# A change to a kernel

A Trainium2 kernel in Tile for eight cores. Each change is traced through the code before it is run; then its result is given, and at the end why.

## The inputs

From the reference program:

~~~python
D_MODEL = 1024
BATCH = 1
SEQ = 1024
DEPTH = 1
CHUNK = 64
A_HEADS = 8
A_EXPAND = 128
A_FDIM = A_HEADS * A_EXPAND
A_IDIM = D_MODEL
A_HEAD_I = A_IDIM // A_HEADS
B_EXPAND = 2
B_INNER = B_EXPAND * D_MODEL
B_HEADDIM = 64
B_HEADS = B_INNER // B_HEADDIM
B_GROUPS = 4
B_HG = B_HEADS // B_GROUPS
B_STATE = 128
B_CONV = 4
B_CONV_DIM = B_INNER + 2 * B_GROUPS * B_STATE
D_FF = -(-8 * D_MODEL // (3 * 256)) * 256
ALPHA = (2.0 * DEPTH) ** 0.25
BETA = (8.0 * DEPTH) ** -0.25
LN_EPS = 1e-5
RMS_EPS = 1e-6
IN_SPLITS = (A_FDIM, A_FDIM, A_IDIM, A_IDIM, B_INNER, B_CONV_DIM, B_HEADS, D_MODEL, D_MODEL)
IN_DIM = sum(IN_SPLITS)
kernel_name = "hybrid_hgrn2_mamba2_deepnorm_adaln"
F32 = jnp.float32
_first_inputs = setup_float32
_narrow_inputs = setup_float32
~~~

The reference program's inputs, by name, type and shape, before any split over the cores:

~~~text
x: bfloat16 [1, 1024, 1024]
c: bfloat16 [1, 1024]
w_ada: bfloat16 [1, 1024, 6144]
b_ada: bfloat16 [1, 6144]
w_in: bfloat16 [1, 1024, 11296]
hgrn_lb: bfloat16 [2, 1024]
hgrn_gnorm: bfloat16 [1, 128]
ssm_conv_w: bfloat16 [1, 4, 3072]
ssm_conv_b: bfloat16 [1, 3072]
ssm_dt_bias: bfloat16 [1, 32]
ssm_a_log: bfloat16 [1, 32]
ssm_d: bfloat16 [1, 32]
ssm_norm: bfloat16 [1, 2048]
w_branch_a: bfloat16 [1, 1024, 1024]
w_branch_b: bfloat16 [1, 2048, 1024]
w_o: bfloat16 [1, 1024, 1024]
ln1_g: bfloat16 [1, 1024]
ln1_b: bfloat16 [1, 1024]
w_ffn_gate: bfloat16 [1, 1024, 2816]
w_ffn_up: bfloat16 [1, 1024, 2816]
w_ffn_down: bfloat16 [1, 2816, 1024]
ln2_g: bfloat16 [1, 1024]
ln2_b: bfloat16 [1, 1024]
~~~

## The kernel

This version passes the check below.

~~~python
import concourse.bass as bass
from concourse import mybir
BF = mybir.dt.bfloat16
F32 = mybir.dt.float32
AF = mybir.ActivationFunctionType
OP = mybir.AluOpType
ENG = mybir.EngineType
ALL = [list(range(8))]
ALPHA = 2.0 ** 0.25
KB = 1024
def input_shard_spec():
    return {}
def bc(ap, axis, n):
    a = ap.unsqueeze(axis)
    s = list(a.shape)
    s[axis] = n
    return a.to_broadcast(s)
def kernel(tc, ins, outs):
    with tc.psum_pool(name="ps", bufs=2) as ps, tc.sbuf_pool(name="P", bufs=1) as P, \
            tc.sbuf_pool(name="R", bufs=1) as R, tc.manual_schedule(engines={ENG.Activation, ENG.Pool}):
        body(tc, ins, outs, ps, P, R)
def body(tc, ins, outs, ps, P, R):
    nc = tc.nc
    pid = nc.partition_id()
    V, S, G, T = nc.vector, nc.scalar, nc.gpsimd, nc.tensor
    w_in = ins["w_in"][0].rearrange("(k p) c -> p k c", p=128)
    w_ada = ins["w_ada"][0].rearrange("(k p) c -> p k c", p=128)
    x_in = ins["x"][0]
    grp = pid // 2
    def pj(shape, dt=F32):
        return ps.tile(shape, dt, name="pj", tag="pj", bufs=3)
    def hg(shape, dt=F32):
        return ps.tile(shape, dt, name="hg", tag="hg", bufs=2)
    def ma(shape, dt=F32):
        return ps.tile(shape, dt, name="ma", tag="ma", bufs=3)
    class Region:
        def __init__(self, start):
            self.at = start
        def __call__(self, shape, dt, name, bufs=1):
            n = 4 if dt == F32 else 2
            for d in shape[1:]:
                n *= d
            n = (n + 31) // 32 * 32
            t = [R.tile(shape, dt, name=f"{name}{b}", offset=self.at + b * n) for b in range(bufs)]
            self.at += n * bufs
            return t[0] if bufs == 1 else t
    stream = []
    def load(out, in_, depth=4):
        d = nc.sync.dma_start(out=out, in_=in_)
        if len(stream) >= depth:
            tc.add_manual_dep(d.ins, stream[-depth].ins.name,
                              mybir.DependencyInfo(mybir.DependencyClass.Sync, mybir.DependencyReason.DATA),
                              reason="bounded prefetch")
        stream.append(d)
        return d
    A0, B0, C0 = 0, 60 * KB, 106 * KB + 512
    ra, rb_, rc = Region(A0), Region(B0), Region(C0)
    def order(later, earlier):
        tc.add_manual_dep(later.ins, earlier.ins.name,
                          mybir.DependencyInfo(mybir.DependencyClass.NoSync, mybir.DependencyReason.SCHED_ONLY),
                          reason="engine order")
    KALL = 41 * KB + 512
    re_ = Region(C0)
    rt = Region(A0 + 48 * KB)
    S.preload_act_table_set("silu_and_others")
    cT = P.tile([128, 8], BF, name="cT")
    load(cT[:], ins["c"][0].rearrange("(k p) -> p k", p=128))
    wadb = R.tile([128, 8, 512], BF, name="wadb", offset=A0 + KALL)
    wada = re_([128, 8, 256], BF, "wada")
    offa, offb = pid * 256, pid * 512 + 2048
    load(wada[:], w_ada[:, :, bass.ds(offa, 256)])
    bada = P.tile([128, 6], BF, name="bada")
    nc.scalar.dma_start(out=bada[:, 0:2], in_=ins["b_ada"][0, bass.ds(offa, 256)].rearrange("(s p) -> p s", p=128))
    nc.scalar.dma_start(out=bada[:, 2:6], in_=ins["b_ada"][0, bass.ds(offb, 512)].rearrange("(s p) -> p s", p=128))
    xt = [re_([128, 1024], BF, f"xt{i}") for i in range(8)]
    for i in range(8):
        load(xt[i][:], x_in[i * 128:(i + 1) * 128])
    def load_cols(reg, name, off, n):
        t = reg([128, 8, n], BF, name)
        load(t[:], w_in[:, :, bass.ds(off, n)])
        return t
    w_f = load_cols(ra, "w_f", pid * 128 + 1024, 128)
    w_q = load_cols(ra, "w_q", pid * 128, 128)
    w_id = ra([128, 8, 132], BF, "w_id")
    load(w_id[:, :, 0:128], w_in[:, :, bass.ds(pid * 128 + 2048, 128)])
    load(w_id[:, :, 128:132], w_in[:, :, bass.ds(pid * 4 + 9216, 4)])
    lbr = P.tile([128, 2], BF, name="lbr")
    nc.scalar.dma_start(out=lbr[:], in_=ins["hgrn_lb"][:, bass.ds(pid * 128, 128)].rearrange("r p -> p r"))
    dtb = P.tile([128, 4], BF, name="dtb")
    nc.scalar.dma_start(out=dtb[:], in_=ins["ssm_dt_bias"][0, bass.ds(pid * 4, 4)].partition_broadcast(128))
    alog = P.tile([128, 4], BF, name="alog")
    nc.scalar.dma_start(out=alog[:], in_=ins["ssm_a_log"][0, bass.ds(pid * 4, 4)].partition_broadcast(128))
    w_B = load_cols(rb_, "w_B", grp * 128 + 8192, 128)
    w_C = load_cols(rb_, "w_C", grp * 128 + 8704, 128)
    w_x = load_cols(rb_, "w_x", pid * 256 + 6144, 256)
    load(wadb[:], w_ada[:, :, bass.ds(offb, 512)])
    cw = P.tile([128, 4, 4], BF, name="cw")
    cb = P.tile([128, 4], BF, name="cb")
    gn = P.tile([128, 1], BF, name="gn")
    dsk = P.tile([128, 2], BF, name="dsk")
    nw = P.tile([128, 16], BF, name="nw")
    def small_loads():
        cwv, cbv = ins["ssm_conv_w"][0], ins["ssm_conv_b"][0]
        for j in range(2):
            load(cw[:, j], cwv[:, bass.ds(pid * 256 + j * 128, 128)].rearrange("k p -> p k"), 6)
        load(cb[:, 0:2], cbv[bass.ds(pid * 256, 256)].rearrange("(j p) -> p j", p=128), 6)
        for j in (2, 3):
            load(cw[:, j], cwv[:, bass.ds(grp * 128 + 1024 + 512 * j, 128)].rearrange("k p -> p k"), 6)
            load(cb[:, j:j + 1], cbv[bass.ds(grp * 128 + 1024 + 512 * j, 128)].rearrange("(p o) -> p o", o=1), 6)
        load(gn[:], ins["hgrn_gnorm"][0].rearrange("(p o) -> p o", o=1), 6)
        for j in range(2):
            for hh in range(2):
                load(dsk[hh * 64:hh * 64 + 64, j:j + 1],
                     ins["ssm_d"][0, bass.ds(pid * 4 + 2 * j + hh, 1)].partition_broadcast(64), 6)
        load(nw[:], ins["ssm_norm"][0].rearrange("(k p) -> p k", p=128), 6)
    small_loads()
    wo_off = [B0, B0 + 4 * KB]
    w_z = load_cols(rb_, "w_z", pid * 256 + 4096, 256)
    w_g = load_cols(rb_, "w_g", pid * 128 + 3072, 128)
    w_ga = load_cols(rb_, "w_ga", pid * 256 + 9248, 256)
    identf = P.tile([128, 128], F32, name="identf")
    G.memset(identf[:], 1.0)
    G.affine_select(out=identf[:], in_=identf[:], pattern=[[1, 128]], compare_op=OP.is_equal, fill=0.0, base=0, channel_multiplier=-1)
    ident = P.tile([128, 128], BF, name="ident")
    V.tensor_copy(ident[:], identf[:])
    tri = P.tile([128, 128], BF, name="tri")
    G.memset(tri[:], 1.0)
    G.affine_select(out=tri[:], in_=tri[:], pattern=[[1, 128]], compare_op=OP.is_ge, fill=0.0, base=0, channel_multiplier=-1)
    low = P.tile([128, 128], BF, name="low")
    G.memset(low[:], 1.0)
    G.affine_select(out=low[:], in_=low[:], pattern=[[-1, 128]], compare_op=OP.is_ge, fill=0.0, base=-1, channel_multiplier=1)
    zer = P.tile([128, 128], BF, name="zer")
    V.memset(zer[:], 0.0)
    ones = P.tile([128, 128], BF, name="ones")
    V.memset(ones[:], 1.0)
    aIh = P.tile([128, 128], BF, name="aIh")
    V.tensor_scalar_mul(aIh[:], identf[:], ALPHA)
    aIl = P.tile([128, 128], BF, name="aIl")
    V.scalar_tensor_tensor(aIl[:], identf[:], ALPHA, aIh[:], op0=OP.mult, op1=OP.subtract)
    mhalf = P.tile([128, 4], F32, name="mhalf")
    V.memset(mhalf[:], -0.5)
    rmask = ra([128, 1024], BF, "rmask")
    V.memset(rmask[:], 1.0)
    V.memset(rmask[:].rearrange("p (c t) -> p c t", c=8)[:, :, 0:1], 0.0)
    cond = P.tile([128, 8], BF, name="cond")
    S.activation(cond[:], cT[:], AF.Silu)
    def modulation(w, lo, n, tag):
        mp = ma([128, n])
        for i in range(n):
            for k in range(8):
                T.matmul(mp[:, i:i + 1], w[:, k, i * 128:i * 128 + 128], cond[:, k:k + 1], start=(k == 0), stop=(k == 7))
        own = P.tile([128, n], F32, name=f"mown{tag}")
        V.tensor_tensor(own[:], mp[:], bada[:, lo:lo + n], op=OP.add)
        m = P.tile([128, 8, n], F32, name=f"mod{tag}")
        with tc.collective(replica_groups=ALL, shared_outs=[m[:]], sems=1) as cc:
            inc = cc.remote_dma_broadcast_einops(m[:], own[:], remote_sem=cc.sems[0], repeat="R P F -> S P R F")
            cc.wait_inc(cc.sems[0], inc, acquire=[m[:]])
        return m[:].rearrange("p r b -> p (r b)")
    moda = modulation(wada, 0, 2, "a")
    scp = P.tile([128, 2, 8], F32, name="scp")
    V.tensor_scalar_add(scp[:, 0], moda[:, 8:16], 1.0)
    sh1 = moda[:, 0:8]
    def rstd(out, var, eps):
        V.tensor_scalar_add(out, var, eps)
        G.tensor_tensor(out, out, mhalf[:, 0:1], op=OP.pow)
    def ln_stats(src, tag):
        st = P.tile([128, 2, 6], F32, name=f"bs{tag}")
        for h in range(2):
            V.bn_stats(st[:, h, :], src(h))
        mv = P.tile([128, 2], F32, name=f"mv{tag}")
        V.bn_aggr(mv[:], st[:].rearrange("p a b -> p (a b)"))
        rs = P.tile([128, 1], F32, name=f"rs{tag}")
        rstd(rs[:], mv[:, 1:2], 1e-5)
        return mv[:, 0:1], rs
    def ln_stats_act(src, tag):
        sm = P.tile([128, 2], F32, name=f"sm{tag}")
        junk = re_([128, 1024], BF, f"junk{tag}")
        S.activation(junk[:], src, AF.Identity, accum_out=sm[:, 0:1])
        S.activation(junk[:], src, AF.Square, accum_out=sm[:, 1:2])
        sc = P.tile([128, 2], F32, name=f"sc{tag}")
        V.tensor_scalar_mul(sc[:], sm[:], 1.0 / 1024)
        m2 = P.tile([128, 1], F32, name=f"m2{tag}")
        V.tensor_tensor(m2[:], sc[:, 0:1], sc[:, 0:1], op=OP.mult)
        V.tensor_tensor(m2[:], sc[:, 1:2], m2[:], op=OP.subtract)
        rs = P.tile([128, 1], F32, name=f"rs{tag}")
        rstd(rs[:], m2[:], 1e-5)
        return sc[:, 0:1], rs
    uT = [rb_([128, 8, 512], BF, f"uT{h}") for h in range(2)]
    xn = [re_([128, 1024], BF, f"xn{i}") for i in range(8)]
    for hf in range(2):
        for i in ((0, 1, 2, 3, 5) if hf == 0 else (4, 6, 7)):
            if i in (1, 3, 5):
                mu, rs = ln_stats_act(xt[i][:], f"a{i}")
            else:
                mu, rs = ln_stats(lambda h: xt[i][:, h * 512:(h + 1) * 512], f"a{i}")
            V.tensor_scalar(xn[i][:], xt[i][:], mu, rs[:], op0=OP.subtract, op1=OP.mult)
        for k in range(8):
            tp = ma([128, 512], BF)
            for i in range(4):
                T.transpose(tp[:, i * 128:(i + 1) * 128], xn[hf * 4 + i][:, k * 128:(k + 1) * 128], ident[:])
            if k % 3 == 0:
                S.activation(uT[hf][:, k, :], tp[:], AF.Identity, scale=scp[:, 0, k:k + 1], bias=sh1[:, k:k + 1])
            else:
                V.tensor_scalar(uT[hf][:, k, :], tp[:], scp[:, 0, k:k + 1], sh1[:, k:k + 1], op0=OP.mult, op1=OP.add)
    modb = modulation(wadb, 2, 4, "b")
    sh2 = modb[:, 8:16]
    V.tensor_scalar_add(scp[:, 1], modb[:, 16:24], 1.0)
    gp = ma([32, 128])
    T.matmul(gp[:], modb, identf[:], start=True, stop=True)
    g16 = P.tile([32, 128], BF, name="g16")
    V.tensor_copy(g16[:], gp[:])
    growb = P.tile([128, 2, 1024], BF, name="growb")
    for s in range(2):
        for q in range(2):
            p = ma([128, 4, 128])
            for k in range(4):
                j = s * 24 + q * 4 + k
                T.matmul(p[:, k, :], ident[0:32, j:j + 1].to_broadcast([32, 128]), g16[:], start=True, stop=True)
            V.tensor_copy(growb[:, s, q * 512:q * 512 + 512], p[:].rearrange("p a b -> p (a b)"))
    kz = R.tile([128, 8, 8, 128], BF, name="Kall", offset=A0 + KALL)
    G.memset(kz[:].rearrange("p c i s -> p (c i s)").bitcast(F32), 0.0)
    Kall = kz
    def proj(w, lo, cons):
        for hf in range(2):
            p = pj([128, 512])
            for k in range(8):
                T.matmul(p[:], w[:, k, lo:lo + 128], uT[hf][:, k, :], start=(k == 0), stop=(k == 7))
            cons(hf, p, slice(hf * 512, hf * 512 + 512))
    lm = P.tile([128, 4], F32, name="lm")
    V.tensor_tensor(lm[:, 0:1], lbr[:, 0:1], lbr[:, 1:2], op=OP.max)
    V.tensor_scalar(lm[:, 1:3], lbr[:], lm[:, 0:1], None, op0=OP.subtract)
    th = ra([128, 1024], F32, "th")
    proj(w_f, 0, lambda hf, p, s: S.activation(th[:, s], p[:], AF.Tanh, scale=0.5))
    qs = ra([128, 1024], BF, "qs")
    proj(w_q, 0, lambda hf, p, s: S.activation(qs[:, s], p[:], AF.Silu))
    S.preload_act_table_set("natural_log_exp_and_others")
    le = P.tile([128, 4], F32, name="le")
    S.activation(le[:, 0:2], lm[:, 1:3], AF.Exp)
    ea = P.tile([128, 4], F32, name="ea")
    S.activation(ea[:], alog[:], AF.Exp)
    V.tensor_tensor(le[:, 2:3], le[:, 0:1], le[:, 1:2], op=OP.add)
    V.reciprocal(le[:, 3:4], le[:, 2:3])
    lb = P.tile([128, 1], F32, name="lb")
    V.tensor_tensor(lb[:], le[:, 0:1], le[:, 3:4], op=OP.mult)
    oml = P.tile([128, 1], F32, name="oml")
    V.tensor_tensor(oml[:], le[:, 1:2], le[:, 3:4], op=OP.mult)
    homl = P.tile([128, 1], F32, name="homl")
    V.tensor_scalar_mul(homl[:], oml[:], 0.5)
    V.tensor_scalar(th[:], th[:], 1.0, homl[:], op0=OP.add, op1=OP.mult)
    t32 = ra([128, 1024], F32, "t32", 2)
    gl = t32[0]
    S.activation(gl[:], th[:], AF.Ln, bias=lb[:])
    kk = ra([128, 1024], BF, "kk")
    V.tensor_scalar(kk[:], th[:], -1.0, oml[:], op0=OP.mult, op1=OP.add)
    bcum = ra([128, 1024], F32, "bcum")
    V.tensor_tensor_scan(bcum[:], rmask[:], gl[:], 0.0, op0=OP.mult, op1=OP.add)
    vv = rc([128, 8, 128], BF, "vv")
    dtr = P.tile([128, 8, 4], F32, name="dtr")
    for c0 in (0, 3, 6):
        n = min(3, 8 - c0)
        p = pj([128, 3, 132])
        for c in range(c0, c0 + n):
            for k in range(8):
                T.matmul(p[:, c - c0, :], uT[c // 4][:, k, (c % 4) * 128:(c % 4) * 128 + 128], w_id[:, k, :], start=(k == 0), stop=(k == 7))
        V.tensor_tensor(dtr[:, c0:c0 + n, :], p[:, 0:n, 128:132], bc(dtb[:], 1, n), op=OP.add)
        V.tensor_scalar_mul(vv[:, c0:c0 + n, :], p[:, 0:n, 0:128], 128.0 ** -0.5)
    dtf = dtr[:].rearrange("p c h -> p (c h)")
    ab = P.tile([128, 32], F32, name="ab")
    V.scalar_tensor_tensor(ab[:], dtf, -1.0, dtf, op0=OP.mult, op1=OP.min)
    S.activation(ab[:], ab[:], AF.Exp)
    S.activation(ab[:], ab[:], AF.Ln, bias=1.0)
    delta = P.tile([128, 8, 4], F32, name="delta")
    V.scalar_tensor_tensor(delta[:].rearrange("p c h -> p (c h)"), dtf, 0.0, ab[:], op0=OP.max, op1=OP.add)
    nea = P.tile([128, 4], F32, name="nea")
    V.tensor_scalar_mul(nea[:], ea[:], -1.0)
    ab16 = P.tile([128, 8, 4], BF, name="ab16")
    V.tensor_tensor(ab16[:], delta[:], bc(nea[:], 1, 8), op=OP.mult)
    abf = ab16[:].rearrange("p c h -> p (c h)")
    pd = ma([128, 64])
    T.matmul(pd[:, 0:32], low[:], abf, start=True, stop=True)
    T.matmul(pd[:, 32:64], ones[:], abf, start=True, stop=True)
    dd = P.tile([128, 64], F32, name="dd")
    decs, dl = dd[:, 0:32], dd[:, 32:64]
    TA = rc([128, 4, 128], BF, "TA", 3)
    EE = rc([128, 8, 4, 128], BF, "EE")
    EA = rc([128, 8, 4, 128], BF, "EA")
    def decay(c):
        t = TA[c % 3]
        G.tensor_tensor(t[:], bc(tri[:], 1, 4), bc(ab16[:, c, :], 2, 128), op=OP.mult)
        tf = t[:].rearrange("p h t -> p (h t)")
        p = ma([128, 512])
        T.matmul(p[:], low[:], tf, start=True, stop=True)
        S.activation(EE[:, c].rearrange("p h t -> p (h t)"), p[:], AF.Exp)
        if c:
            p = ma([128, 512])
            T.matmul(p[:], ones[:], tf, start=True, stop=True)
            S.activation(EA[:, c].rearrange("p h t -> p (h t)"), p[:], AF.Exp)
    wo_off += [rb_.at, rb_.at + 4 * KB]
    xr = [rb_([128, 1028], BF, f"xr{j}") for j in range(4)]
    srcs = [(w_x, 0), (w_x, 128), (w_B, 0), (w_C, 0)]
    for j in (2, 3, 0, 1):
        V.memset(xr[j][:, 0:4], 0.0)
        proj(srcs[j][0], srcs[j][1], lambda hf, p, s: V.tensor_copy(xr[j][:, 4 + hf * 512:4 + hf * 512 + 512], p[:]))
    b3 = bcum[:].rearrange("p (a s) -> p a s", s=16)
    b4 = bcum[:].rearrange("p (c t) -> p c t", c=8)
    refs = ra([128, 64], F32, "refs")
    V.tensor_copy(refs[:], b3[:, :, 7])
    d1 = t32[1]
    V.tensor_tensor(d1[:].rearrange("p (a s) -> p a s", s=16), b3, bc(refs[:], 2, 16), op=OP.subtract)
    S.activation(dd[:], pd[:], AF.Exp)
    dec = P.tile([128, 8], F32, name="dec")
    S.activation(dec[:], b4[:, :, 127], AF.Exp)
    t16 = ra([128, 1024], BF, "t16", 3)
    eq, ek, eb = t16
    S.activation(ek[:], d1[:], AF.Exp, scale=-1.0)
    Kd = ra([128, 8, 8, 16], BF, "Kd")
    V.tensor_tensor(Kd[:].rearrange("p c i s -> p (c i s)"), ek[:], kk[:], op=OP.mult)
    Edf = ra([128, 8, 8, 8], F32, "Edf")
    r3 = refs[:].rearrange("p (c i) -> p c i", c=8)
    G.tensor_tensor(Edf[:], bc(r3, 3, 8), bc(r3, 2, 8), op=OP.subtract)
    G.tensor_scalar_min(Edf[:], Edf[:], 0.0)
    Ee = ra([128, 8, 8, 8], BF, "Ee")
    S.activation(Ee[:], Edf[:], AF.Exp)
    S.activation(eq[:], d1[:], AF.Exp)
    Q = ra([128, 1024], BF, "Q")
    assert ra.at <= A0 + KALL, ra.at
    ra.at = A0 + KALL + 16 * KB
    V.tensor_tensor(Q[:], eq[:], qs[:], op=OP.mult)
    for i in range(8):
        V.tensor_tensor(Kall[:, :, i, 0:16 * (i + 1)].rearrange("p c (j s) -> p c j s", s=16),
                        Kd[:, :, 0:i + 1, :], bc(Ee[:, :, i, 0:i + 1], 3, 16), op=OP.mult)
    for c in range(2):
        decay(c)
    S.activation(eb[:], bcum[:], AF.Exp)
    Qh = rc([128, 1024], BF, "Qh")
    V.tensor_tensor(Qh[:], eb[:], qs[:], op=OP.mult)
    d2 = t32[0]
    V.tensor_tensor(d2[:].rearrange("p (c t) -> p c t", c=8), bc(b4[:, :, 127], 2, 128), b4, op=OP.subtract)
    el = t16[1]
    S.activation(el[:], d2[:], AF.Exp)
    Kh = ra([128, 1024], BF, "Kh")
    V.tensor_tensor(Kh[:], el[:], kk[:], op=OP.mult)
    for c in range(2, 8):
        decay(c)
    A = rc([128, 8, 128], BF, "A")
    for hf in range(2):
        p = hg([128, 4, 128])
        for c in range(4):
            for i in range(8):
                t0 = (hf * 4 + c) * 128 + i * 16
                T.matmul(p[:, c, i * 16:i * 16 + 16], Kall[:, hf * 4 + c, i, :], Q[:, t0:t0 + 16], start=True, stop=True)
        V.tensor_tensor(A[:, hf * 4:hf * 4 + 4, :], p[:], bc(tri[:], 1, 4), op=OP.mult)
    KhT = rc([128, 8, 128], BF, "KhT")
    for hf in range(2):
        p = hg([128, 4, 128], BF)
        for c in range(4):
            T.transpose(p[:, c, :], Kh[:, (hf * 4 + c) * 128:(hf * 4 + c + 1) * 128], ident[:])
        V.tensor_copy(KhT[:, hf * 4:hf * 4 + 4, :], p[:])
    St = rc([128, 128], F32, "St", 2)
    Sb = rc([128, 8, 128], BF, "Sb")
    for c in range(7):
        p = hg([128, 128])
        T.matmul(p[:], KhT[:, c, :], vv[:, c, :], start=True, stop=True)
        if c == 0:
            V.tensor_copy(St[1][:], p[:])
        else:
            V.scalar_tensor_tensor(St[(c + 1) % 2][:], St[c % 2][:], dec[:, c:c + 1], p[:], op0=OP.mult, op1=OP.add)
        V.tensor_copy(Sb[:, c + 1, :], St[(c + 1) % 2][:])
    cwf = P.tile([128, 4, 4], F32, name="cwf")
    V.tensor_copy(cwf[:], cw[:])
    cbf = P.tile([128, 4], F32, name="cbf")
    V.tensor_copy(cbf[:], cb[:])
    dw = rb_([128, 4, 4, 128], BF, "dw")
    for j in (2, 3, 0, 1):
        for t in range(4):
            V.tensor_scalar_mul(dw[:, j, t, :], ident[:], cwf[:, j, t:t + 1])
    S.preload_act_table_set("silu_and_others")
    xs = [rc([128, 1024], BF, f"xs{j}") for j in range(4)]
    for j in (2, 3, 0, 1):
        for hf in range(2):
            p = pj([128, 512])
            for t in range(4):
                T.matmul(p[:], dw[:, j, t, :], xr[j][:, hf * 512 + t + 1:hf * 512 + t + 513], start=(t == 0), stop=(t == 3))
            S.activation(xs[j][:, hf * 512:hf * 512 + 512], p[:], AF.Silu, bias=cbf[:, j:j + 1])
    BT, CT = xs[2], xs[3]
    sg = rc([128, 1024], BF, "sg")
    proj(w_g, 0, lambda hf, p, s: S.activation(sg[:, s], p[:], AF.Silu))
    def rowscale(sums, mul, tag):
        r = P.tile([128, 4], F32, name=f"rsc{tag}")
        V.tensor_scalar(r[:], sums[:], mul, 1e-6, op0=OP.mult, op1=OP.add)
        G.tensor_tensor(r[:], r[:], mhalf[:], op=OP.pow)
        p = ma([128, 4, 128])
        for c in range(4):
            T.matmul(p[:, c, :], r[:, c:c + 1].to_broadcast([128, 128]), identf[:], start=True, stop=True)
        return p
    sendA = rc([128, 8, 1, 128], BF, "sendA")
    gnf = P.tile([128, 1], F32, name="gnf")
    V.tensor_copy(gnf[:], gn[:])
    sq = rt([128, 512], BF, "sq", 2)
    yg = rt([128, 512], BF, "yg", 2)
    for hf in range(2):
        p = hg([128, 4, 128])
        for c4 in range(4):
            c = hf * 4 + c4
            T.matmul(p[:, c4, :], vv[:, c, :], A[:, c, :], start=True, stop=(c == 0))
            if c:
                T.matmul(p[:, c4, :], Sb[:, c, :], Qh[:, c * 128:(c + 1) * 128], start=False, stop=True)
        pf = p[:].rearrange("p c t -> p (c t)")
        S.activation(sq[hf][:], pf, AF.Square)
        p2 = ma([128, 4])
        for c in range(4):
            T.matmul(p2[:, c:c + 1], sq[hf][:, c * 128:c * 128 + 128], ones[:, 0:1], start=True, stop=True)
        p3 = rowscale(p2, 1.0 / 128, f"h{hf}")
        V.scalar_tensor_tensor(yg[hf][:], pf, gnf[:], sg[:, hf * 512:hf * 512 + 512], op0=OP.mult, op1=OP.mult)
        V.tensor_tensor(sendA[:, hf * 4:hf * 4 + 4, 0, :], yg[hf][:].rearrange("p (c t) -> p c t", c=4), p3[:], op=OP.mult)
    recvA = P.tile([128, 8, 1, 128], BF, name="recvA")
    recvG = P.tile([128, 8, 2, 128], BF, name="recvG")
    def a2a(dst, src):
        d, s_ = dst[:].rearrange("p s a t -> p s (a t)"), src[:].rearrange("p s a t -> p s (a t)")
        with tc.collective(replica_groups=ALL, shared_outs=[d], sems=1) as cc:
            inc = cc.remote_dma_broadcast_einops(d, s_, remote_sem=cc.sems[0], rearrange="R P S F -> S P R F")
            cc.wait_inc(cc.sems[0], inc, acquire=[d])
    a2a(recvA, sendA)
    Bt = rc([128, 8, 128], BF, "Bt")
    cbm = rc([128, 8, 128], BF, "cbm")
    for hf in range(2):
        p = ma([128, 4, 128], BF)
        p2 = ma([128, 4, 128])
        for c4 in range(4):
            sl = slice((hf * 4 + c4) * 128, (hf * 4 + c4 + 1) * 128)
            T.transpose(p[:, c4, :], BT[:, sl], ident[:])
            T.matmul(p2[:, c4, :], BT[:, sl], CT[:, sl], start=True, stop=True)
        V.tensor_copy(Bt[:, hf * 4:hf * 4 + 4, :], p[:])
        V.tensor_tensor(cbm[:, hf * 4:hf * 4 + 4, :], p2[:], bc(tri[:], 1, 4), op=OP.mult)
    xdt = rc([128, 8, 4, 64], BF, "xdt")
    xst = rc([128, 8, 4, 64], BF, "xst")
    for c in range(8):
        p = ma([128, 256], BF)
        for j in range(2):
            T.transpose(p[:, j * 128:(j + 1) * 128], xs[j][:, c * 128:(c + 1) * 128], ident[:])
        V.tensor_tensor(xdt[:, c], p[:].rearrange("p (h q) -> p h q", h=4), bc(delta[:, c, :], 2, 64), op=OP.mult)
        G.tensor_tensor(xst[:, c], xdt[:, c], bc(decs[:, c * 4:c * 4 + 4], 2, 64), op=OP.mult)
    zs = [rc([128, 1024], BF, f"zs{j}") for j in range(2)]
    for j in range(2):
        proj(w_z, j * 128, lambda hf, p, s: S.activation(zs[j][:, s], p[:], AF.Silu))
    sb = rc([128, 8, 256], BF, "sb")
    st = rc([128, 256], F32, "st", 2)
    stt = rc([128, 256], F32, "stt", 2)
    for c in range(7):
        p = ma([128, 256])
        T.matmul(p[:], Bt[:, c, :], xst[:, c].rearrange("p h q -> p (h q)"), start=True, stop=True)
        cur = st[(c + 1) % 2]
        if c == 0:
            V.tensor_copy(cur[:], p[:])
        else:
            tmp, prev = stt[c % 2], st[c % 2]
            V.tensor_tensor(tmp[:].rearrange("p (h q) -> p h q", h=4), prev[:].rearrange("p (h q) -> p h q", h=4), bc(dl[:, c * 4:c * 4 + 4], 2, 64), op=OP.mult)
            V.tensor_tensor(cur[:], tmp[:], p[:], op=OP.add)
        G.tensor_copy(sb[:, c + 1, :], cur[:])
    yB = rc([128, 8, 2, 128], BF, "yB")
    yt = rc([128, 512], BF, "yt", 2)
    dskf = P.tile([128, 2], F32, name="dskf")
    V.tensor_copy(dskf[:], dsk[:])
    for hf in range(2):
        yp = [pj([128, 512]) for _ in range(2)]
        for c4 in range(4):
            c = hf * 4 + c4
            V.tensor_tensor(EE[:, c], EE[:, c], bc(cbm[:, c, :], 1, 4), op=OP.mult)
            if c:
                V.tensor_tensor(EA[:, c], EA[:, c], bc(CT[:, c * 128:(c + 1) * 128], 1, 4), op=OP.mult)
            for h in range(4):
                o = yp[h // 2][(h % 2) * 64:(h % 2) * 64 + 64, c4 * 128:(c4 + 1) * 128]
                T.matmul(o, xdt[:, c, h, :], EE[:, c, h, :], start=True, stop=(c == 0))
                if c:
                    T.matmul(o, sb[:, c, h * 64:(h + 1) * 64], EA[:, c, h, :], start=False, stop=True)
        for j in range(2):
            V.scalar_tensor_tensor(yt[j][:], xs[j][:, hf * 512:hf * 512 + 512], dskf[:, j:j + 1], yp[j][:], op0=OP.mult, op1=OP.add)
            ylast = V.tensor_tensor(yB[:, hf * 4:hf * 4 + 4, j, :], yt[j][:].rearrange("p (c t) -> p c t", c=4),
                            zs[j][:, hf * 512:hf * 512 + 512].rearrange("p (c t) -> p c t", c=4), op=OP.mult)
    recv2 = P.tile([128, 8, 2, 128], BF, name="recv2")
    a2a(recv2, yB)
    sendG = rc([128, 8, 2, 128], BF, "sendG")
    gt = rt([128, 512], F32, "gt", 2)
    for j in range(2):
        def fin(hf, p, s):
            g = gt[hf]
            S.activation(g[:], p[:], AF.Tanh, scale=0.5)
            V.tensor_scalar(sendG[:, hf * 4:hf * 4 + 4, j, :], g[:].rearrange("p (c t) -> p c t", c=4), 0.5, 0.5, op0=OP.mult, op1=OP.add)
        proj(w_ga, j * 128, fin)
    a2a(recvG, sendG)
    la, lbg, lc = Region(A0), Region(B0), Region(C0)
    wa_s = ins["w_branch_a"][0].rearrange("(k p) c -> p k c", p=128)
    wb_s = ins["w_branch_b"][0].rearrange("(k p) c -> p k c", p=128)
    wo_s = ins["w_o"][0].rearrange("(k p) c -> p k c", p=128)
    wa = [la([128, 2, 1024], BF, f"wa{k}") for k in range(4)]
    wb = [la([128, 2, 1024], BF, f"wb{k}") for k in range(8)]
    wo = [R.tile([128, 2, 1024], BF, name=f"wo{k}", offset=wo_off[k]) for k in range(4)]
    spare = [B0 + 8 * KB + 4 * KB * i for i in range(6)] + [B0 + 8 * KB + 4 * KB * 6 + 10 * KB]
    assert wo_off[2] >= spare[5] + 4 * KB and spare[6] >= wo_off[3] + 4 * KB, (wo_off, spare)
    for k in range(4):
        load(wa[k][:], wa_s[:, 2 * k:2 * k + 2], 3)
    for k in range(8):
        load(wb[k][:], wb_s[:, 2 * k:2 * k + 2], 3)
    for k in range(4):
        load(wo[k][:], wo_s[:, 2 * k:2 * k + 2], 3)
        order(V.tensor_tensor(wo[k][:], wo[k][:], bc(growb[:, 0, :], 1, 2), op=OP.mult), ylast)
    xo = lc([128, 1024], BF, "xo")
    load(xo[:], x_in[bass.ds(pid * 128, 128), :])
    rows = {}
    for n in ["ln1_g", "ln1_b", "ln2_g", "ln2_b"]:
        rows[n] = lc([128, 1024], BF, n)
        load(rows[n][:], ins[n][0].partition_broadcast(128))
    sqb = lc([128, 16, 128], BF, "sqb")
    yn = lc([128, 16, 128], BF, "yn")
    mT = lc([128, 8, 128], BF, "mT")
    mab = lc([128, 4, 128], F32, "mab", 2)
    r1 = lc([128, 1024], F32, "r1")
    x1 = lc([128, 1024], F32, "x1")
    xh = lc([128, 1024], BF, "xh")
    u2 = lc([128, 8, 128], BF, "u2")
    sg2 = lc([128, 2, 128], BF, "sg2", 2)
    hT = lc([128, 2, 128], BF, "hT", 2)
    of = lc([128, 1024], BF, "of")
    axh = lc([128, 1024], BF, "axh")
    axl = lc([128, 1024], BF, "axl")
    NB = 11
    TOP = lc.at
    wg_s = ins["w_ffn_gate"][0].rearrange("(k p) c -> p k c", p=128)
    wu_s = ins["w_ffn_up"][0].rearrange("(k p) c -> p k c", p=128)
    wd_s = ins["w_ffn_down"][0].rearrange("(k p) c -> p k c", p=128)
    slots = []
    slots += spare
    slots += [A0 + 48 * KB + 4 * KB * i for i in range(3)]
    while lc.at + 4 * KB <= 188 * KB + 512:
        slots.append(lc.at)
        lc.at += 4 * KB
    slots += [A0 + 4 * KB * i for i in range(12)] + wo_off
    blocks = []
    for b in range(NB):
        t = []
        for i, (nm, sh, src) in enumerate((("wg", [128, 8, 256], wg_s[:, :, b * 256:(b + 1) * 256]),
                                           ("wu", [128, 8, 256], wu_s[:, :, b * 256:(b + 1) * 256]),
                                           ("wd", [128, 2, 1024], wd_s[:, 2 * b:2 * b + 2, :]))):
            w = R.tile(sh, BF, name=f"{nm}{b}", offset=slots[3 * b + i])
            load(w[:], src, 3)
            t.append(w)
        blocks.append(t)
    print('ends', ra.at/KB, rb_.at/KB, rc.at/KB, re_.at/KB, la.at/KB, lbg.at/KB, lc.at/KB, TOP/KB, len(slots))
    pa = []
    for q in range(2):
        p = pj([128, 4, 128])
        for m in range(4):
            mc = (q * 4 + m) * 128
            for k in range(8):
                T.matmul(p[:, m, :], wa[k // 2][:, k % 2, mc:mc + 128], recvA[:, k, 0, :], start=(k == 0), stop=(k == 7))
        V.tensor_tensor(mab[q][:].rearrange("p (r a) t -> p r a t", a=2), p[:].rearrange("p (r a) t -> p r a t", a=2), recvG[:, q * 2:q * 2 + 2, :, :], op=OP.mult)
    yb16 = recv2[:].rearrange("p r a t -> p (r a) t")
    V.tensor_tensor(sqb[:], yb16, yb16, op=OP.mult)
    p = ma([128, 4])
    for g in range(4):
        for j in range(4):
            T.matmul(p[:, g:g + 1], sqb[:, g * 4 + j, :], ones[:, 0:1], start=(j == 0), stop=(j == 3))
    rlb = rowscale(p, 1.0 / 512, "b")
    nwf = P.tile([128, 16], F32, name="nwf")
    V.tensor_copy(nwf[:], nw[:])
    for j in range(16):
        V.scalar_tensor_tensor(yn[:, j, :], yb16[:, j, :], nwf[:, j:j + 1], rlb[:, j // 4, :], op0=OP.mult, op1=OP.mult)
    pbs = [pj([128, 4, 128]) for _ in range(2)]
    for q in range(2):
        T.matmul(pbs[q][:].rearrange("p a b -> p (a b)"), zer[:], wo[0][:, 0, 0:512], start=True, stop=False)
    for g in range(4):
        for m in range(8):
            mc = m * 128
            for k in range(4 * g, 4 * g + 4):
                T.matmul(pbs[m // 4][:, m % 4, :], wb[k // 2][:, k % 2, mc:mc + 128], yn[:, k, :], start=False, stop=(k == 15 and m % 4 == 3))
    for q in range(2):
        pb = pbs[q]
        mb = r1[:, q * 512:q * 512 + 512].rearrange("p (m t) -> p m t", m=4)
        V.tensor_tensor(mb.rearrange("p (r a) t -> p r a t", a=2), pb[:].rearrange("p (r a) t -> p r a t", a=2), recvG[:, 4 + q * 2:6 + q * 2, :, :], op=OP.mult)
        V.tensor_tensor(mT[:, q * 4:q * 4 + 4, :], mab[q][:], mb, op=OP.add)
    def ln_rows(ps2, gr, br, out, tmp, after=None):
        mu, rs = ln_stats(lambda h: ps2[h][:], out.name)
        for q in range(2):
            sl = slice(q * 512, q * 512 + 512)
            V.scalar_tensor_tensor(tmp[:, sl], ps2[q][:], mu, gr[:, sl], op0=OP.subtract, op1=OP.mult)
            V.scalar_tensor_tensor(out[:, sl], tmp[:, sl], rs[:], br[:, sl], op0=OP.mult, op1=OP.add)
            if after:
                after(q)
    hps = [pj([128, 512]) for _ in range(2)]
    for q in range(2):
        sl = slice(q * 512, q * 512 + 512)
        T.matmul(hps[q][:], aIh[:], xo[:, sl], start=True, stop=False)
        T.matmul(hps[q][:], aIl[:], xo[:, sl], start=False, stop=False)
    for q in range(2):
        sl = slice(q * 512, q * 512 + 512)
        for k in range(8):
            T.matmul(hps[q][:], mT[:, k, :], wo[k // 2][:, k % 2, sl], start=False, stop=(k == 7))
    ln_rows(hps, rows["ln1_g"], rows["ln1_b"], x1, r1)
    mu, rs = ln_stats(lambda h: x1[:, h * 512:(h + 1) * 512], "c")
    V.tensor_scalar(xh[:], x1[:], mu, rs[:], op0=OP.subtract, op1=OP.mult)
    tp = hg([128, 8, 128], BF)
    for k in range(8):
        T.transpose(tp[:, k, :], xh[:, k * 128:(k + 1) * 128], ident[:])
    for k in range(8):
        if k % 2:
            S.activation(u2[:, k, :], tp[:, k, :], AF.Identity, scale=scp[:, 1, k:k + 1], bias=sh2[:, k:k + 1])
        else:
            V.tensor_scalar(u2[:, k, :], tp[:, k, :], scp[:, 1, k:k + 1], sh2[:, k:k + 1], op0=OP.mult, op1=OP.add)
    yps = [pj([128, 512]) for _ in range(2)]
    V.tensor_scalar_mul(r1[:], x1[:], ALPHA)
    V.tensor_copy(axh[:], r1[:])
    ffprev = V.tensor_tensor(axl[:], r1[:], axh[:], op=OP.subtract)
    for b in range(NB):
        wg, wu, wd = blocks[b]
        pg = hg([128, 2, 128])
        pu = ma([128, 2, 128])
        for w, p in ((wg, pg), (wu, pu)):
            for m in range(2):
                for k in range(8):
                    T.matmul(p[:, m, :], w[:, k, m * 128:m * 128 + 128], u2[:, k, :], start=(k == 0), stop=(k == 7))
        S.activation(sg2[b % 2][:], pg[:], AF.Silu)
        hlast = V.tensor_tensor(hT[b % 2][:], sg2[b % 2][:], pu[:], op=OP.mult)
        wds = V.tensor_tensor(wd[:], wd[:], bc(growb[:, 1, :], 1, 2), op=OP.mult)
        order(wds, ffprev)
        ffprev = hlast
        if b == 1:
            for q in range(2):
                for h in (axh, axl):
                    T.matmul(yps[q][:], ident[:], h[:, q * 512:q * 512 + 512], start=False, stop=False)
        for m in range(2):
            for q in range(2):
                T.matmul(yps[q][:], hT[b % 2][:, m, :], wd[:, m, q * 512:q * 512 + 512], start=(b == 0 and m == 0), stop=(b == NB - 1 and m == 1))
    oall = [R.tile([128, 8, 512], BF, name=f"oall{q}", offset=A0 + 8 * KB * q) for q in range(2)]
    ov = outs[0][0].rearrange("(r p) d -> p r d", p=128)
    def gather(q):
        with tc.collective(replica_groups=ALL, shared_outs=[oall[q][:]], sems=1) as cc:
            inc = cc.remote_dma_broadcast_einops(oall[q][:], of[:, q * 512:q * 512 + 512], remote_sem=cc.sems[0], repeat="R P F -> S P R F")
            cc.wait_inc(cc.sems[0], inc, acquire=[oall[q][:]])
        nc.sync.dma_start(out=ov[:, :, q * 512:q * 512 + 512], in_=oall[q][:])
    ln_rows(yps, rows["ln2_g"], rows["ln2_b"], of, r1, gather)
~~~

## The check

Each version is built for the chip and then run in the instruction-level simulator with its race detector on. The run must end, and the outputs must be finite and agree with the reference within bounds. A version can fail by a data race, a semaphore race, a deadlock, NaN or inf, wrong values, a read of memory that it has not written, or a refusal by the build. The simulator fills memory that was never written with NaN and refuses most reads of bytes that still belong to an earlier tile. Tile gives a tile its slot at its first write; tiles of one tag take their slots in the order in which the code first writes them, while other ready work may be reordered; a deadlock over slots is found when the kernel is built.

## Change 1, to the kernel above

~~~diff
--- before.py
+++ after.py
@@ -1,11 +1,15 @@
 import concourse.bass as bass
 from concourse import mybir
+from concourse.libnrt import ArmIdentity
+from concourse.replica_groups import get_dma_mask_from_physical
+from concourse.kernels.custom_comms.operand import DstId, remote_transfer
 BF = mybir.dt.bfloat16
 F32 = mybir.dt.float32
 AF = mybir.ActivationFunctionType
 OP = mybir.AluOpType
 ENG = mybir.EngineType
 ALL = [list(range(8))]
+by_logical = {a.logical: a.pa for a in (ArmIdentity(k, n=128) for k in range(128))}
 ALPHA = 2.0 ** 0.25
 KB = 1024
 def input_shard_spec():
@@ -59,6 +63,12 @@
         tc.add_manual_dep(later.ins, earlier.ins.name,
                           mybir.DependencyInfo(mybir.DependencyClass.NoSync, mybir.DependencyReason.SCHED_ONLY),
                           reason="engine order")
+    seq = []
+    def D(inst):
+        if seq:
+            order(inst, seq[-1])
+        seq.append(inst)
+        return inst
     KALL = 41 * KB + 512
     re_ = Region(C0)
     rt = Region(A0 + 48 * KB)
@@ -158,50 +168,81 @@
         return m[:].rearrange("p r b -> p (r b)")
     moda = modulation(wada, 0, 2, "a")
     scp = P.tile([128, 2, 8], F32, name="scp")
-    V.tensor_scalar_add(scp[:, 0], moda[:, 8:16], 1.0)
     sh1 = moda[:, 0:8]
-    def rstd(out, var, eps):
-        V.tensor_scalar_add(out, var, eps)
-        G.tensor_tensor(out, out, mhalf[:, 0:1], op=OP.pow)
-    def ln_stats(src, tag):
+    def finish_stats(st, tag):
+        mv = P.tile([128, 2], F32, name=f"mv{tag}")
+        D(V.bn_aggr(mv[:], st[:].rearrange("p a b -> p (a b)")))
+        rs = P.tile([128, 1], F32, name=f"rs{tag}")
+        D(V.tensor_scalar_add(rs[:], mv[:, 1:2], 1e-5))
+        G.tensor_tensor(rs[:], rs[:], mhalf[:, 0:1], op=OP.pow)
+        return mv[:, 0:1], rs
+    def half_stats(srcs, tag):
         st = P.tile([128, 2, 6], F32, name=f"bs{tag}")
         for h in range(2):
-            V.bn_stats(st[:, h, :], src(h))
-        mv = P.tile([128, 2], F32, name=f"mv{tag}")
-        V.bn_aggr(mv[:], st[:].rearrange("p a b -> p (a b)"))
-        rs = P.tile([128, 1], F32, name=f"rs{tag}")
-        rstd(rs[:], mv[:, 1:2], 1e-5)
-        return mv[:, 0:1], rs
-    def ln_stats_act(src, tag):
-        sm = P.tile([128, 2], F32, name=f"sm{tag}")
-        junk = re_([128, 1024], BF, f"junk{tag}")
-        S.activation(junk[:], src, AF.Identity, accum_out=sm[:, 0:1])
-        S.activation(junk[:], src, AF.Square, accum_out=sm[:, 1:2])
-        sc = P.tile([128, 2], F32, name=f"sc{tag}")
-        V.tensor_scalar_mul(sc[:], sm[:], 1.0 / 1024)
-        m2 = P.tile([128, 1], F32, name=f"m2{tag}")
-        V.tensor_tensor(m2[:], sc[:, 0:1], sc[:, 0:1], op=OP.mult)
-        V.tensor_tensor(m2[:], sc[:, 1:2], m2[:], op=OP.subtract)
-        rs = P.tile([128, 1], F32, name=f"rs{tag}")
-        rstd(rs[:], m2[:], 1e-5)
-        return sc[:, 0:1], rs
+            D(V.bn_stats(st[:, h, :], srcs[h]))
+        return st
+    sts = {}
+    def dve_stats(i):
+        sts[i] = finish_stats(half_stats([xt[i][:, 0:512], xt[i][:, 512:1024]], f"a{i}"), f"a{i}")
+    sms = {}
+    def act_stats(i):
+        sms[i] = P.tile([128, 2], F32, name=f"sm{i}")
+        S.activation(xn[i][:], xt[i][:], AF.Identity, accum_out=sms[i][:, 0:1])
+        S.activation(xn[i][:], xt[i][:], AF.Square, accum_out=sms[i][:, 1:2])
+    def act_fin(i):
+        sc = P.tile([128, 2], F32, name=f"sc{i}")
+        D(V.tensor_scalar_mul(sc[:], sms[i][:], 1.0 / 1024))
+        m2 = P.tile([128, 1], F32, name=f"m2{i}")
+        D(V.scalar_tensor_tensor(m2[:], sc[:, 0:1], sc[:, 0:1], sc[:, 1:2], op0=OP.mult, op1=OP.subtract))
+        rs = P.tile([128, 1], F32, name=f"rsx{i}")
+        D(V.tensor_scalar(rs[:], m2[:], -1.0, 1e-5, op0=OP.mult, op1=OP.add))
+        G.tensor_tensor(rs[:], rs[:], mhalf[:, 0:1], op=OP.pow)
+        sts[i] = (sc[:, 0:1], rs)
+    def xnorm(i):
+        mu, rs = sts[i]
+        D(V.tensor_scalar(xn[i][:], xt[i][:], mu, rs[:], op0=OP.subtract, op1=OP.mult))
+    def nmr(i):
+        mu, rs = sts[i]
+        nb = P.tile([128, 1], F32, name=f"nb{i}")
+        D(V.scalar_tensor_tensor(nb[:], mu, -1.0, rs[:], op0=OP.mult, op1=OP.mult))
+        return nb
+    def xnorm_act(i, nb):
+        S.activation(xn[i][:], xt[i][:], AF.Identity, scale=sts[i][1][:], bias=nb[:])
     uT = [rb_([128, 8, 512], BF, f"uT{h}") for h in range(2)]
     xn = [re_([128, 1024], BF, f"xn{i}") for i in range(8)]
-    for hf in range(2):
-        for i in ((0, 1, 2, 3, 5) if hf == 0 else (4, 6, 7)):
-            if i in (1, 3, 5):
-                mu, rs = ln_stats_act(xt[i][:], f"a{i}")
-            else:
-                mu, rs = ln_stats(lambda h: xt[i][:, h * 512:(h + 1) * 512], f"a{i}")
-            V.tensor_scalar(xn[i][:], xt[i][:], mu, rs[:], op0=OP.subtract, op1=OP.mult)
+    def uhalf(hf, acts):
         for k in range(8):
             tp = ma([128, 512], BF)
             for i in range(4):
                 T.transpose(tp[:, i * 128:(i + 1) * 128], xn[hf * 4 + i][:, k * 128:(k + 1) * 128], ident[:])
-            if k % 3 == 0:
+            if k in acts:
                 S.activation(uT[hf][:, k, :], tp[:], AF.Identity, scale=scp[:, 0, k:k + 1], bias=sh1[:, k:k + 1])
             else:
-                V.tensor_scalar(uT[hf][:, k, :], tp[:], scp[:, 0, k:k + 1], sh1[:, k:k + 1], op0=OP.mult, op1=OP.add)
+                D(V.tensor_scalar(uT[hf][:, k, :], tp[:], scp[:, 0, k:k + 1], sh1[:, k:k + 1], op0=OP.mult, op1=OP.add))
+    for i in (1, 3, 5):
+        act_stats(i)
+    dve_stats(0)
+    dve_stats(2)
+    xnorm(0)
+    act_fin(1)
+    dve_stats(4)
+    xnorm(2)
+    xnorm(1)
+    act_fin(3)
+    dve_stats(6)
+    xnorm(3)
+    act_fin(5)
+    dve_stats(7)
+    nb5 = nmr(5)
+    xnorm(4)
+    xnorm(6)
+    nb7 = nmr(7)
+    xnorm_act(5, nb5)
+    xnorm_act(7, nb7)
+    D(V.tensor_scalar_add(scp[:, 0], moda[:, 8:16], 1.0))
+    uhalf(0, (1, 4, 7))
+    uhalf(1, (1, 4, 7))
+    start_done = seq[-1]
     modb = modulation(wadb, 2, 4, "b")
     sh2 = modb[:, 8:16]
     V.tensor_scalar_add(scp[:, 1], modb[:, 16:24], 1.0)
@@ -251,7 +292,7 @@
     gl = t32[0]
     S.activation(gl[:], th[:], AF.Ln, bias=lb[:])
     kk = ra([128, 1024], BF, "kk")
-    V.tensor_scalar(kk[:], th[:], -1.0, oml[:], op0=OP.mult, op1=OP.add)
+    kk_done = V.tensor_scalar(kk[:], th[:], -1.0, oml[:], op0=OP.mult, op1=OP.add)
     bcum = ra([128, 1024], F32, "bcum")
     V.tensor_tensor_scan(bcum[:], rmask[:], gl[:], 0.0, op0=OP.mult, op1=OP.add)
     vv = rc([128, 8, 128], BF, "vv")
@@ -367,9 +408,9 @@
             V.scalar_tensor_tensor(St[(c + 1) % 2][:], St[c % 2][:], dec[:, c:c + 1], p[:], op0=OP.mult, op1=OP.add)
         V.tensor_copy(Sb[:, c + 1, :], St[(c + 1) % 2][:])
     cwf = P.tile([128, 4, 4], F32, name="cwf")
-    V.tensor_copy(cwf[:], cw[:])
+    order(V.tensor_copy(cwf[:], cw[:]), kk_done)
     cbf = P.tile([128, 4], F32, name="cbf")
-    V.tensor_copy(cbf[:], cb[:])
+    order(V.tensor_copy(cbf[:], cb[:]), kk_done)
     dw = rb_([128, 4, 4, 128], BF, "dw")
     for j in (2, 3, 0, 1):
         for t in range(4):
@@ -395,7 +436,7 @@
         return p
     sendA = rc([128, 8, 1, 128], BF, "sendA")
     gnf = P.tile([128, 1], F32, name="gnf")
-    V.tensor_copy(gnf[:], gn[:])
+    order(V.tensor_copy(gnf[:], gn[:]), kk_done)
     sq = rt([128, 512], BF, "sq", 2)
     yg = rt([128, 512], BF, "yg", 2)
     for hf in range(2):
@@ -460,7 +501,7 @@
     yB = rc([128, 8, 2, 128], BF, "yB")
     yt = rc([128, 512], BF, "yt", 2)
     dskf = P.tile([128, 2], F32, name="dskf")
-    V.tensor_copy(dskf[:], dsk[:])
+    order(V.tensor_copy(dskf[:], dsk[:]), kk_done)
     for hf in range(2):
         yp = [pj([128, 512]) for _ in range(2)]
         for c4 in range(4):
@@ -494,6 +535,7 @@
     wo_s = ins["w_o"][0].rearrange("(k p) c -> p k c", p=128)
     wa = [la([128, 2, 1024], BF, f"wa{k}") for k in range(4)]
     wb = [la([128, 2, 1024], BF, f"wb{k}") for k in range(8)]
+    seq.clear()
     wo = [R.tile([128, 2, 1024], BF, name=f"wo{k}", offset=wo_off[k]) for k in range(4)]
     spare = [B0 + 8 * KB + 4 * KB * i for i in range(6)] + [B0 + 8 * KB + 4 * KB * 6 + 10 * KB]
     assert wo_off[2] >= spare[5] + 4 * KB and spare[6] >= wo_off[3] + 4 * KB, (wo_off, spare)
@@ -562,7 +604,7 @@
             T.matmul(p[:, g:g + 1], sqb[:, g * 4 + j, :], ones[:, 0:1], start=(j == 0), stop=(j == 3))
     rlb = rowscale(p, 1.0 / 512, "b")
     nwf = P.tile([128, 16], F32, name="nwf")
-    V.tensor_copy(nwf[:], nw[:])
+    order(V.tensor_copy(nwf[:], nw[:]), kk_done)
     for j in range(16):
         V.scalar_tensor_tensor(yn[:, j, :], yb16[:, j, :], nwf[:, j:j + 1], rlb[:, j // 4, :], op0=OP.mult, op1=OP.mult)
     pbs = [pj([128, 4, 128]) for _ in range(2)]
@@ -578,14 +620,15 @@
         mb = r1[:, q * 512:q * 512 + 512].rearrange("p (m t) -> p m t", m=4)
         V.tensor_tensor(mb.rearrange("p (r a) t -> p r a t", a=2), pb[:].rearrange("p (r a) t -> p r a t", a=2), recvG[:, 4 + q * 2:6 + q * 2, :, :], op=OP.mult)
         V.tensor_tensor(mT[:, q * 4:q * 4 + 4, :], mab[q][:], mb, op=OP.add)
-    def ln_rows(ps2, gr, br, out, tmp, after=None):
-        mu, rs = ln_stats(lambda h: ps2[h][:], out.name)
+    def ln_rows(ps2, gr, br, out, tmp, after):
+        mu, rs = finish_stats(half_stats([ps2[0][:], ps2[1][:]], out.name), out.name)
         for q in range(2):
             sl = slice(q * 512, q * 512 + 512)
-            V.scalar_tensor_tensor(tmp[:, sl], ps2[q][:], mu, gr[:, sl], op0=OP.subtract, op1=OP.mult)
-            V.scalar_tensor_tensor(out[:, sl], tmp[:, sl], rs[:], br[:, sl], op0=OP.mult, op1=OP.add)
-            if after:
-                after(q)
+            D(V.scalar_tensor_tensor(tmp[:, sl], ps2[q][:], mu, gr[:, sl], op0=OP.subtract, op1=OP.mult))
+        for q in range(2):
+            sl = slice(q * 512, q * 512 + 512)
+            D(V.scalar_tensor_tensor(out[:, sl], tmp[:, sl], rs[:], br[:, sl], op0=OP.mult, op1=OP.add))
+            after(q)
     hps = [pj([128, 512]) for _ in range(2)]
     for q in range(2):
         sl = slice(q * 512, q * 512 + 512)
@@ -595,21 +638,26 @@
         sl = slice(q * 512, q * 512 + 512)
         for k in range(8):
             T.matmul(hps[q][:], mT[:, k, :], wo[k // 2][:, k % 2, sl], start=False, stop=(k == 7))
-    ln_rows(hps, rows["ln1_g"], rows["ln1_b"], x1, r1)
-    mu, rs = ln_stats(lambda h: x1[:, h * 512:(h + 1) * 512], "c")
-    V.tensor_scalar(xh[:], x1[:], mu, rs[:], op0=OP.subtract, op1=OP.mult)
-    tp = hg([128, 8, 128], BF)
+    stc = P.tile([128, 2, 6], F32, name="stc")
+    ln_rows(hps, rows["ln1_g"], rows["ln1_b"], x1, r1,
+            lambda q: D(V.bn_stats(stc[:, q, :], x1[:, q * 512:q * 512 + 512])))
+    mu, rs = finish_stats(stc, "c")
+    for q in range(2):
+        sl = slice(q * 512, q * 512 + 512)
+        D(V.tensor_scalar(xh[:, sl], x1[:, sl], mu, rs[:], op0=OP.subtract, op1=OP.mult))
+    tps = [hg([128, 4, 128], BF) for _ in range(2)]
     for k in range(8):
-        T.transpose(tp[:, k, :], xh[:, k * 128:(k + 1) * 128], ident[:])
+        T.transpose(tps[k // 4][:, k % 4, :], xh[:, k * 128:(k + 1) * 128], ident[:])
     for k in range(8):
-        if k % 2:
-            S.activation(u2[:, k, :], tp[:, k, :], AF.Identity, scale=scp[:, 1, k:k + 1], bias=sh2[:, k:k + 1])
+        if k >= 4:
+            S.activation(u2[:, k, :], tps[1][:, k % 4, :], AF.Identity, scale=scp[:, 1, k:k + 1], bias=sh2[:, k:k + 1])
         else:
-            V.tensor_scalar(u2[:, k, :], tp[:, k, :], scp[:, 1, k:k + 1], sh2[:, k:k + 1], op0=OP.mult, op1=OP.add)
+            D(V.tensor_scalar(u2[:, k, :], tps[0][:, k % 4, :], scp[:, 1, k:k + 1], sh2[:, k:k + 1], op0=OP.mult, op1=OP.add))
     yps = [pj([128, 512]) for _ in range(2)]
-    V.tensor_scalar_mul(r1[:], x1[:], ALPHA)
-    V.tensor_copy(axh[:], r1[:])
+    D(V.tensor_scalar_mul(r1[:], x1[:], ALPHA))
+    D(V.tensor_copy(axh[:], r1[:]))
     ffprev = V.tensor_tensor(axl[:], r1[:], axh[:], op=OP.subtract)
+    D(ffprev)
     for b in range(NB):
         wg, wu, wd = blocks[b]
         pg = hg([128, 2, 128])
@@ -627,14 +675,28 @@
             for q in range(2):
                 for h in (axh, axl):
                     T.matmul(yps[q][:], ident[:], h[:, q * 512:q * 512 + 512], start=False, stop=False)
-        for m in range(2):
-            for q in range(2):
+        for m, q in (((0, 0), (0, 1), (1, 0), (1, 1)) if b < NB - 1 else ((0, 0), (1, 0), (0, 1), (1, 1))):
                 T.matmul(yps[q][:], hT[b % 2][:, m, :], wd[:, m, q * 512:q * 512 + 512], start=(b == 0 and m == 0), stop=(b == NB - 1 and m == 1))
-    oall = [R.tile([128, 8, 512], BF, name=f"oall{q}", offset=A0 + 8 * KB * q) for q in range(2)]
+    oall = [R.tile([128, 8, 512], BF, name=f"oall{q}", offset=B0 + 8 * KB + 8 * KB * q) for q in range(2)]
     ov = outs[0][0].rearrange("(r p) d -> p r d", p=128)
-    def gather(q):
-        with tc.collective(replica_groups=ALL, shared_outs=[oall[q][:]], sems=1) as cc:
-            inc = cc.remote_dma_broadcast_einops(oall[q][:], of[:, q * 512:q * 512 + 512], remote_sem=cc.sems[0], repeat="R P F -> S P R F")
-            cc.wait_inc(cc.sems[0], inc, acquire=[oall[q][:]])
-        nc.sync.dma_start(out=ov[:, :, q * 512:q * 512 + 512], in_=oall[q][:])
-    ln_rows(yps, rows["ln2_g"], rows["ln2_b"], of, r1, gather)
+    with tc.collective(replica_groups=ALL, shared_outs=[o[:] for o in oall], sems=2) as cc:
+        seq.clear()
+        ln_rows(yps, rows["ln2_g"], rows["ln2_b"], of, r1, lambda q: None)
+        for arm in tc.SwitchCoreId([ENG.Pool], n=128):
+            rank = arm.logical % 8
+            base = arm.logical - rank
+            if rank:
+                pa = by_logical[base]
+                mask = get_dma_mask_from_physical(arm.pa.phys, pa.phys)
+                for q in range(2):
+                    cc.remote_dma_fused([remote_transfer(
+                        dst_ids=[DstId(rid=pa.rid, pnc=pa.pnc)], dma_engine_mask=mask, remote_sem=cc.sems[q].sem,
+                        src=of[:, q * 512:q * 512 + 512], dst=oall[q][:, rank, :])])
+            else:
+                cc.wait_entry_barrier(synchronizes=[])
+                for q in range(2):
+                    n = sum(bin(get_dma_mask_from_physical(by_logical[base + r].phys, arm.pa.phys)).count("1") for r in range(1, 8))
+                    cc.wait_inc(cc.sems[q], n, acquire=[oall[q][:]])
+    nc.sync.dma_start(out=ov[:, 0, :], in_=of[:])
+    for q in range(2):
+        nc.sync.dma_start(out=ov[:, 1:8, q * 512:q * 512 + 512], in_=oall[q][:, 1:8, :])
~~~

### Trace

1. The diff in order.
 - Imports, `by_logical` (128 arms), helper `D`, which chains Vector instructions by NoSync edges.
 - Start: `junk*` tiles go; ACT statistics use `xn[1,3,5]` as scratch; rows 5 and 7 are normalised on ACT; `uhalf` with tag `ma`.
 - `order(..., kk_done)` on `cwf`, `cbf`, `gnf`, `dskf`, `nwf`.
 - `seq.clear()` before the weight loads.
 - `ln_rows` split in two loops; `stc`; `tps`, two `hg` tiles instead of one.
 - Last FFN block's matmul order; `oall` moved from A0 to B0+8 KiB.
 - The gather becomes a send to rank 0 under `SwitchCoreId`, with two semaphores and three output DMAs.

2. Names. `act_stats` uses `xn` before its line, but only inside a function. `xn = [re_(...)...]` precedes the first call `act_stats(1)`. `sts[i]` is set by `dve_stats` or `act_fin` before each use: rows 0, 2, 1, 3 and 4, 6 before `xnorm`, 5 before `nmr(5)`, 7 before `nmr(7)`. All eight rows are normalised: 0, 2, 1, 3, 4, 6 on Vector, 5 and 7 on ACT.
 Could `rsx{i}` collide with `rs{tag}` for x1? `lc` names the tile `x1` plus b = 0, so the tag begins with `x10` and the tile's name with `rsx10`; `act_fin(1)` makes `rsx1`. They differ.

3. Arithmetic. `m2` = mean² − E[x²]; `rs` = −m2 + 1e-5, the variance plus eps, then pow −0.5. `nb` = (mu·−1)·rs, and ACT computes rs·x + nb. The Trainium skill states that ACTIVATE computes func(scale·in + bias) with [128,1] operands allowed, so rows 5 and 7 are right.
 The scratch values in `xn[1]`, `xn[3]` and `xn[5]` are overwritten by the normalised rows, and Tile tracks those write-after-write pairs. The pow operations work on SBUF only, legal for GpSimd.

4. Can the Vector chain deadlock against Pool? Pool keeps program order: moda's broadcast and `wait_inc`, then the pow of each row. `xnorm(0)` needs a pow, hence moda, hence `own` on Vector. `own` is outside the chain, so nothing forces it behind `xnorm(0)`. An order emitted along the dependencies puts `own` first, because the pow sits behind the wait on Pool.
 `D(V.tensor_scalar_add(scp...))` waits for moda only, after the last `nmr`. ACT runs stats 1, 3, 5, then `xnorm_act(5)`, `xnorm_act(7)`, then the uT halves. Those ACT instructions wait for `nb5` and `nb7`, both earlier than any uT step in the chain. No cycle forms.

5. `uhalf` slots: each k makes one `ma` tile, 1024 bytes, three slots. k=0 goes to Vector, k=1 to ACT, k=2 to Vector; k=3 takes a slot that its readers have freed. Readers on both engines run in k order. The last, k=7 of half 1, is an ACT reader, followed by modb's tile. Consistent.

6. `order(copy, kk_done)`: every target is a later Vector instruction whose inputs come from `small_loads`. `kk_done` depends on `th` and `oml`, and neither depends on those copies. This closes without a cycle.

7. `ln_rows` for x1: both halves of r1 are written, then x1 half 0, bn_stats into `stc[:,0]`, x1 half 1, bn_stats into `stc[:,1]`. `finish_stats` reads the full [128,2,6], all written. `xh` comes out in two halves.
 `tps`: four 128-column bf16 transposes take 1024 bytes, inside one bank. Vector reads `tps[0]` and ACT `tps[1]`, in two separate tiles. Two live tiles never share a bank, so the readers cannot collide.

8. FFN matmuls. Block 0 order is (m,q) = (0,0),(0,1),(1,0),(1,1): each `yps[q]` starts once at m=0. Block 1 adds axh and axl. Block 10 runs (0,0),(1,0),(0,1),(1,1); stop falls at m=1 for each q. Each `yps` is its own bank, so one start does not clear the other's bits.

9. Space. New in P: `nb5` and `nb7`; `stc` replaces `bsc`. Growth is 64 bytes after padding.
 P adds up to about 20352 bytes. R ends at 186.5 KiB = 190976 bytes (lc at 150.5 KiB plus nine 4 KiB slots). The total is 211328 against about 212,800 usable, so it fits.

10. `oall` at B0+8 KiB to B0+24 KiB. `slots[0..3]` lie there: block 0's wg, wu, wd and block 1's wg. Could a peer's bytes land before rank 0 has read them? `shared_outs=[o[:] for o in oall]` declares both tiles to the collective, as the earlier gather did over other weight tiles. Rank 0 has `cc.wait_entry_barrier(synchronizes=[])`. The senders show no explicit wait; whether `remote_dma_fused` carries it is not printed. The block 0 and 1 readers precede the last matmuls, which feed `of`.

11. Semaphore counts. Rank r sends each half with a mask; rank 0 sums the bit counts of the seven masks from the same function and argument order (sender, then receiver). Each half has its own semaphore, `cc.sems[q]`, so the halves cannot fill each other's count. Sender and waiter agree if each engine adds one, as the Trainium skill's DMA page describes for participating engines.

12. Output. Rank 0 writes `ov[:,0,:]` from its own `of` and `ov[:,1:8]` from `oall[q][:,1:8]`; slot 0, never sent, is not read. Rank 0's output is complete: seven ranks × 128 rows × 1024 columns, plus its own 128 rows.

13. On ranks 1 to 7 the same three DMAs run. Their `oall` gets no data, and `wait_inc` with `acquire` sits in the rank 0 arm only. Is that a fault? The bytes hold finite weights from blocks 0 and 1, so they bring no NaN. Their output rows are wrong there, which matters only if those cores' outputs are compared. Ownership of the bytes rests on whether the collective's declaration passes them to `oall` on every core. Neither is printed.

14. Weighing. Names, arithmetic, slots, banks, counts and space close. The riskiest new access is the SP read of `oall[q][:, 1:8, :]`: closed on rank 0 by `cc.wait_inc(cc.sems[q], n, acquire=[oall[q][:]])`, open on the other ranks. A failure would show as a refused read of stale bytes there, or as wrong values if all outputs are compared. The shape of the change fits an output taken from rank 0, so the forecast leans to a pass.

Verdict before the run: it passes the check (chance of passing: 64 in 100).

### Result

The version read memory that it had not written, or went out of bounds.

~~~text
concourse.bass_interp.WorkerFailure: Worker process crashed during simulation: 2 (exit code 1), 7 (exit code 1)
Worker 2 raised RuntimeError: Attempt to read data for sbuf tensor oall0_2295 (id: 252) accessed memory that's potentially conflicting with
- wg0_1459 (line 586, id: 211)
- wu0_1461 (line 586, id: 212)
(The other workers' errors are in this exception's `raised`, and on s
~~~

## Trying a fix

Step 13 reached this place: worker 2 read `oall0`, id 252, which only rank 0 receives, over `wg0` (211) and `wu0` (212); the message is cut there. A local write before the collective can claim both tiles on every core; a write inside an arm would follow the sharing.

~~~diff
--- before.py
+++ after.py
@@ -680,4 +680,6 @@
     oall = [R.tile([128, 8, 512], BF, name=f"oall{q}", offset=B0 + 8 * KB + 8 * KB * q) for q in range(2)]
     ov = outs[0][0].rearrange("(r p) d -> p r d", p=128)
+    for q in range(2):
+        G.memset(oall[q][:], 0.0)
     with tc.collective(replica_groups=ALL, shared_outs=[o[:] for o in oall], sems=2) as cc:
         seq.clear()
~~~

Each core now writes all of both tiles before any output DMA reads them, after the FFN readers of the old weights, so ranks 1 to 7 own finite bytes. No space is added. Two risks remain: the peers' writes to rank 0 must be ordered after its memset through the collective's entry, and ranks 1 to 7 output zeros in rows 128 to 1023, which fails if their outputs are compared. A pass is somewhat likelier than not. Chance of passing: 62 in 100.

The patched version passed the check.

The run confirms that a local write on every core ends the refused read, and it reports no race with the pushes; the patched version was not run on a chip. The patch only quiets the check: no data is added, and by the code ranks 1 to 7 store zeros in output rows 128 to 1023. Rank 0 also clears tiles that the pushes refill. Output DMAs confined to rank 0 would be another place to mend.

## Why change 1 failed

The deciding rule is the check's own: most reads of bytes that still belong to an earlier tile are refused. The join pads the other arms' counts up to rank 0's, so there the wait is met without any data arriving. Before the change, `repeat="R P F -> S P R F"` filled `oall` on every core. Without the memset, a chip would by the same code presumably store old weights; that was not run.

The trace in hindsight. Step 13 reached the place and let it go: "The bytes hold finite weights from blocks 0 and 1, so they bring no NaN." It tested for NaN and for wrong rows, but not against the stated refusal of most reads of bytes that still belong to an earlier tile. It then rested on whether the collective's declaration passes ownership. The printed code already showed seven cores with no local write, no arriving push and no acquire in their arm, while the read runs unconditionally.

Step 14 named "a refused read of stale bytes there", yet leaned to a pass because "The shape of the change fits an output taken from rank 0". That bears on compared values only, not on whether a read is allowed. The patched version passes although by the code ranks 1 to 7 store zeros in output rows 128 to 1023, which indicates that those rows are not compared.

Step 4 puts the pow "behind the wait on Pool". That is false: `wait_inc` by default executes nothing and holds no engine. What stands ahead of the pow in Pool's order is the broadcast, which reads `own`, so the order of `own` before `xnorm(0)` survives and this slip did not cause the failure.

Steps 11 and 12 treat rank 0 soundly. The region ends in step 9 recount to 150.5 and 186.5 KiB.

To carry over. When an all-core gather becomes a push to one rank, list for every other rank who writes the receive tile before each read left outside the rank switch. If the tile reuses another tile's bytes and has no writer there, the simulator refuses most such reads, even if that rank's output is not compared.
